# A change to a kernel

A Trainium2 kernel in Tile. Each change is traced through the code before it is run; then its result is given, and at the end why.

## The inputs

From the reference program:

~~~python
D_MODEL = 1024
BATCH = 1
SEQ = 256
DEPTH = 1
MEM_LEN = 256
CONV_W = 512
CONV_WIDTH = 3
ATT_HEADS = 8
ATT_DH = 64
ATT_W = ATT_HEADS * ATT_DH
MOBA_BLOCK = 256
MOBA_TOPK = 3
Q_CHUNK = 16
MEM_HEADS = 4
MEM_DH = 128
MEM_W = MEM_HEADS * MEM_DH
NUM_BUCKETS = 32
MAX_EXACT = NUM_BUCKETS // 2
MAX_DISTANCE = 1024
D_FF = 2816
FFN_CONV_WIDTH = 3
N_BRANCHES = 3
RMS_EPS = 1e-6
NEG = -1e30
IN_SPLITS = [CONV_W, CONV_W, CONV_W, ATT_W, ATT_W, ATT_W, MEM_W, D_MODEL, D_MODEL, D_MODEL]
IN_COLS = sum(IN_SPLITS)
IN_OFFSETS = list(np.cumsum(IN_SPLITS)[:-1])
kernel_name = "hybrid_conv_moba_mem_gated_block"
_drawn_inputs = setup_inputs
def setup_inputs(seed: int = 0) -> dict:
    key = jax.random.key(seed)
    ks = jax.random.split(key, 20)
    def nrm(k, shape, scale):
        return jax.random.normal(k, shape, jnp.float32) * scale
    def gain(k):
        return 1.0 + nrm(k, (DEPTH, D_MODEL), 0.05)
    return {
        "x": nrm(ks[0], (BATCH, SEQ, D_MODEL), 1.0),
        "mem": nrm(ks[1], (BATCH, MEM_LEN, D_MODEL), 1.0),
        "rel_bias": nrm(ks[2], (NUM_BUCKETS, ATT_HEADS), 0.5),
        "g_pre_mix": gain(ks[3]),
        "g_post_mix": gain(ks[4]),
        "g_pre_ffn": gain(ks[5]),
        "g_post_ffn": gain(ks[6]),
        "g_mem": gain(ks[7]),
        "w_in": nrm(ks[8], (DEPTH, D_MODEL, IN_COLS), D_MODEL ** -0.5),
        "b_gate": nrm(ks[9], (DEPTH, N_BRANCHES * D_MODEL), 0.01),
        "conv_mix_w": nrm(ks[10], (DEPTH, CONV_WIDTH, CONV_W), CONV_WIDTH ** -0.5),
        "w_conv_out": nrm(ks[11], (DEPTH, CONV_W, D_MODEL), CONV_W ** -0.5),
        "w_attn_out": nrm(ks[12], (DEPTH, ATT_W, D_MODEL), ATT_W ** -0.5),
        "w_mem_kv": nrm(ks[13], (DEPTH, D_MODEL, 2 * MEM_W), D_MODEL ** -0.5),
        "w_mem_out": nrm(ks[14], (DEPTH, MEM_W, D_MODEL), MEM_W ** -0.5),
        "w_out": nrm(ks[15], (DEPTH, D_MODEL, D_MODEL), D_MODEL ** -0.5),
        "w_up": nrm(ks[16], (DEPTH, D_MODEL, 2 * D_FF), D_MODEL ** -0.5),
        "ffn_conv_w": nrm(ks[17], (DEPTH, FFN_CONV_WIDTH, 2 * D_FF), FFN_CONV_WIDTH ** -0.5),
        "ffn_conv_b": nrm(ks[18], (DEPTH, 2 * D_FF), 0.01),
        "w_down": nrm(ks[19], (DEPTH, D_FF, D_MODEL), D_FF ** -0.5),
    }
def setup_inputs(seed=0):
    import zlib
    import numpy as np
    out = dict(_drawn_inputs(seed))
    spreads = {}
    factors = {'g_mem': 8.0, 'b_gate': 8.0, 'ffn_conv_b': 6.877, 'rel_bias': 4.922}
    for name, (base, spread) in spreads.items():
        noise = np.random.default_rng([zlib.crc32(name.encode()), seed]).standard_normal(out[name].shape)
        drawn = base * np.exp(spread * noise) if base else spread * noise
        out[name] = __import__('jax').numpy.asarray(drawn.astype(out[name].dtype))
    for name, factor in factors.items():
        out[name] = (out[name] * factor).astype(out[name].dtype)
    return out
~~~

## The kernel

This version passes the check below.

~~~python
import math
from contextlib import ExitStack
import numpy as np
import concourse.bass as bass
import concourse.tile as tile
from concourse import mybir
from concourse._compat import with_exitstack
from concourse.masks import make_identity
F32 = mybir.dt.float32
F32R = mybir.dt.float32r
BF16 = mybir.dt.bfloat16
AF = mybir.ActivationFunctionType
ALU = mybir.AluOpType
AX = mybir.AxisListType
PSUM = bass.MemoryType.PSUM
P = 128
D = 1024
S = 256
KT = D // P
NT = S // P
H = 8
DH = 64
HM = 4
CW = 512
DFF = 2816
NFB = DFF // P
NB = 32
NEG = -1e30
EPS = 1e-6
TOEP = 384
WARM = 14
YB = 6
def rel_bucket_table():
    dist = 255 - np.arange(TOEP)
    n = np.maximum(dist, 0)
    nf = np.maximum(n, NB // 2).astype(np.float32)
    large = NB // 2 + (np.log(nf / np.float32(NB // 2)) / np.float32(math.log(1024 / (NB // 2)))
                       * np.float32(NB - NB // 2)).astype(np.int32)
    bucket = np.where(n < NB // 2, n, np.minimum(large, NB - 1))
    table = np.zeros((NB + 1, TOEP), np.float32)
    table[bucket, np.arange(TOEP)] = 1.0
    table[:, dist < 0] = 0.0
    table[NB, dist < 0] = NEG
    return table
@with_exitstack
def trunk(ctx, tc, x, mem, rel_bias, g_pre_mix, g_post_mix, g_pre_ffn, g_post_ffn, g_mem, w_in, b_gate,
          conv_mix_w, w_conv_out, w_attn_out, w_mem_kv, w_mem_out, w_out, w_up, ffn_conv_w, ffn_conv_b,
          w_down, buckets, out):
    nc = tc.nc
    const = ctx.enter_context(tc.tile_pool(name="const", bufs=1))
    sb = ctx.enter_context(tc.tile_pool(name="sb", bufs=1))
    wp = ctx.enter_context(tc.tile_pool(name="wp", bufs=1))
    wk = ctx.enter_context(tc.tile_pool(name="wk", bufs=2))
    ps = ctx.enter_context(tc.tile_pool(name="ps", bufs=4, space=PSUM))
    dr = ctx.enter_context(tc.tile_pool(name="dr", bufs=1, space=bass.MemoryType.DRAM))
    def tok(t):
        return slice(t * P, (t + 1) * P)
    def f32(ap):
        return ap.bitcast(F32)
    def bank(name="mm"):
        return ps.tile([P, 512], F32, tag="mm", name=name, bufs=4)
    def acc(name):
        return [ps.tile([P, 512], F32, tag="acc", name=f"{name}{i}", bufs=4) for i in range(2)]
    x_sb = sb.tile([P, NT, D], F32, tag="x", name="x_sb")
    m_sb = sb.tile([P, NT, D], F32, tag="E", name="m_sb")
    def load_tokens(dst, src, c):
        nc.sync.dma_start(dst[:, :, c:c + 512], src[:, c:c + 512].rearrange("(t p) c -> p t c", p=P))
    load_tokens(m_sb, mem, 0)
    misc = sb.tile([P, 1024], F32, tag="z", name="misc")
    rows, rows1, rows2, bk = misc[:8, :P], misc[:52, 896:], misc[:, P:3 * P].rearrange("p (a b) -> p a b", b=P), misc[:NB + 1, 512:512 + TOEP]
    nc.scalar.dma_start(rows[:8], g_mem.rearrange("a (n p) -> (a n) p", p=P))
    rb = const.tile([NB + 1, H], F32, name="rb")
    warm = wk.tile([P, 512], BF16, tag="junk", name="warm", bufs=1)
    ident = const.tile([P, P], F32, name="ident")
    ones = const.tile([P, P], F32, name="ones")
    mhalf = const.tile([P, 1], F32, name="mhalf")
    nc.vector.memset(warm, 0.0)
    nc.vector.memset(ones, 1.0)
    nc.vector.memset(mhalf, -0.5)
    nc.vector.memset(rb, 1.0)
    make_identity(nc, ident)
    nc.gpsimd.dma_start(rb[:NB], rel_bias)
    nc.gpsimd.dma_start(bk, buckets)
    nc.gpsimd.dma_start(rows2[:88, 0], ffn_conv_w[0:2, :].rearrange("a (n p) -> (a n) p", p=P))
    nc.gpsimd.dma_start(rows2[:44, 1], ffn_conv_w[2:3, :].rearrange("a (n p) -> (a n) p", p=P))
    nc.gpsimd.dma_start(rows2[44:88, 1], ffn_conv_b.rearrange("a (n p) -> (a n) p", p=P))
    NCH = DFF // 256
    grans, pieces = [], []
    def plan_cols(w, c0, n):
        kt = w.shape[0] // P
        step = 1024 // kt
        for c in range(c0, c0 + n, 256):
            m = min(256, n)
            grans.append((w[:, c:c + m].rearrange("(k p) c -> p k c", p=P), kt, m))
            for b in range(0, m, step):
                pieces.append((len(grans) - 1, slice(0, kt), slice(b, b + step)))
    def plan_ktiles(w, c0, n, per=None):
        per = per or 2048 // n
        step = 1024 // n
        for k in range(0, w.shape[0] // P, per):
            grans.append((w[k * P:(k + per) * P, c0:c0 + n].rearrange("(k p) c -> p k c", p=P), per, n))
            for b in range(0, per, step):
                pieces.append((len(grans) - 1, slice(b, b + step), slice(0, n)))
    for k in (0, 1):
        grans.append((w_mem_kv[tok(k), 512:].rearrange("(k p) c -> p k c", p=P), 1, 512))
        pieces.append((k, slice(0, 1), slice(0, 512)))
    plan_ktiles(w_mem_kv[256:], 512, 512, 2)
    plan_cols(w_mem_kv, 0, 512)
    plan_ktiles(w_in, 2560, 512)
    for c0 in (1536, 2048, 3072, 512, 1024, 0):
        plan_cols(w_in, c0, 512)
    merges = ["g00 y00 g01 g02 y01", "g10 y10 g11 y11 g12 y02 y12"]
    merges += [f"g{q}0 y{q}0 g{q}1 y{q}1 g{q}2 y{q}2" for q in (2, 3)]
    merges = [(m[0], int(m[1]), int(m[2])) for m in " ".join(merges).split()]
    for what, q, n in merges:
        if what == "g":
            plan_cols(w_in, 3584 + n * D + q * 256, 256)
        else:
            plan_cols((w_conv_out, w_attn_out, w_mem_out)[n], q * 256, 256)
    plan_ktiles(w_out, 0, D)
    downs = []
    for c in range(NCH + 1):
        if c < NCH:
            plan_cols(w_up, DFF + c * 256, 256)
            plan_cols(w_up, c * 256, 256)
        if c:
            plan_ktiles(w_down[(c - 1) * 256:c * 256], 0, D)
    RAWS, PARTS, AHEAD = 3, 5, 3
    raws, parts = [], []
    used, freed = 0, 0
    def load_until(n):
        while len(raws) < min(n, len(grans)):
            view, a, b = grans[len(raws)]
            raw = wp.tile([P, 2048], F32, tag="raw", name="raw", bufs=RAWS)
            v = raw[:, :a * b].rearrange("p (a b) -> p a b", b=b)
            nc.sync.dma_start(v, view)
            raws.append(v)
    def split_until(n):
        while len(parts) < min(n, len(pieces), freed + PARTS):
            g, ra, rb_ = pieces[len(parts)]
            load_until(g + RAWS)
            v = raws[g][:, ra, rb_]
            n_ = v.shape[2]
            size = v.shape[1] * n_
            hi = wp.tile([P, 1024], F32R, tag="wh", name="wh", bufs=PARTS)[:, :size].rearrange("p (a b) -> p a b", b=n_)
            lo = wp.tile([P, 1024], F32R, tag="wl", name="wl", bufs=PARTS)[:, :size].rearrange("p (a b) -> p a b", b=n_)
            nc.scalar.activation(hi, v, AF.Copy)
            nc.vector.tensor_tensor(lo, v, f32(hi), ALU.subtract)
            parts.append((hi, lo))
    def weights(hold=False):
        nonlocal used, freed
        if not hold:
            freed = used
        split_until(used + 1 + AHEAD)
        used += 1
        return parts[used - 1]
    def mm_cols(dst, wh, wl, ah, al):
        kt = wh.shape[1]
        for k in range(kt):
            nc.tensor.matmul(dst, wh[:, k], ah[:, k], start=(k == 0), stop=False)
            nc.tensor.matmul(dst, wh[:, k], al[:, k], start=False, stop=False)
            nc.tensor.matmul(dst, wl[:, k], ah[:, k], start=False, stop=(k == kt - 1))
    def mm_ktile(dsts, wh, wl, ah, al, first, last):
        for a, w in ((ah, wh), (ah, wl), (al, wh)):
            for d, c in dsts:
                nc.tensor.matmul(d, a, w[:, c:c + 512], start=(first and w is wh and a is ah),
                                 stop=(last and a is al))
    def mm3(dst, a, b, first=True, last=True):
        for n, (i, j) in enumerate(((0, 0), (0, 1), (1, 0))):
            nc.tensor.matmul(dst, a[i], b[j], start=(first and n == 0), stop=(last and n == 2))
    def hilo(hi, lo, src, scale=1.0):
        nc.scalar.activation(hi, src, AF.Copy, scale=scale)
        if isinstance(scale, float) and scale == 1.0:
            nc.vector.tensor_tensor(lo, src, f32(hi), ALU.subtract)
        else:
            nc.vector.scalar_tensor_tensor(lo, src, scale, f32(hi), op0=ALU.mult, op1=ALU.subtract)
    def small(name, n=1):
        return wk.tile([P, n], F32, tag=f"small{n}", name=name, bufs=8)
    def square(src, ss):
        junk = wk.tile([P, 512], F32, tag="junk", name="junk", bufs=1)
        nc.scalar.activation(junk[:, :src.shape[-1]], src, AF.Square, scale=D ** -0.5, accum_out=ss)
    def rstd_of(parts_, name):
        ms = small("ms")
        if len(parts_) == 2:
            nc.vector.tensor_scalar(ms, parts_[0], parts_[1], EPS, op0=ALU.add, op1=ALU.add)
        else:
            nc.vector.tensor_scalar(ms, parts_[0], EPS, None, op0=ALU.add)
        r = small(name)
        nc.gpsimd.tensor_tensor(r, ms, mhalf, op=ALU.pow)
        return r
    def rstd_full(src, name):
        ss = small("ss", 2)
        for i in range(2):
            square(src[:, i * 512:(i + 1) * 512], ss[:, i:i + 1])
        return rstd_of([ss[:, 0:1], ss[:, 1:2]], name)
    def spread(rs, name):
        dg = wk.tile([P, NT, P], F32, tag="dg", name="dg", bufs=1)
        for t in range(NT):
            nc.vector.tensor_scalar_mul(dg[:, t], ident, rs[t])
        p = bank("sp")
        for t in range(NT):
            nc.tensor.matmul(p[:, t * P:(t + 1) * P], ones, dg[:, t], start=True, stop=True)
        r = const.tile([P, S], F32, name=name)
        nc.vector.tensor_copy(r, p[:, :S])
        return r
    def two(p):
        return p.rearrange("p (b s) -> p b s", s=S)
    def twice(r):
        return r[:, None, :].broadcast_to([P, 2, S])
    def transpose_pair(dst, src, g, k):
        p = bank("tp")
        for kk in range(2):
            for t in range(NT):
                nc.tensor.transpose(p[:, kk * S + t * P:kk * S + (t + 1) * P],
                                    src[:, t, (k + kk) * P:(k + kk + 1) * P], ident)
        for kk in range(2):
            hilo(dst[:, 0, k + kk], dst[:, 1, k + kk], p[:, kk * S:(kk + 1) * S], g[:, k + kk:k + kk + 1])
    def blocks(nb, a, evac):
        p, wh, wl = None, None, None
        for b in range(nb):
            if wh is None:
                wh, wl = weights()
                at = 0
            if b % 2 == 0:
                p = bank("ft")
            mm_cols(p[:, (b % 2) * S:(b % 2 + 1) * S], wh[:, :, at:at + P], wl[:, :, at:at + P], a[:, 0], a[:, 1])
            at += P
            if at == wh.shape[2]:
                wh = None
            if b % 2:
                evac(b - 1, p)
            yield
    def run(gen):
        for _ in gen:
            pass
    def to_parts(dst, scale=1.0):
        return lambda b, p: hilo(dst[:, 0, b:b + 2], dst[:, 1, b:b + 2], two(p), scale)
    load_until(1)
    load_tokens(m_sb, mem, 512)
    load_until(3)
    load_tokens(x_sb, x, 0)
    load_tokens(x_sb, x, 512)
    r0 = 0
    for src, n in ((g_pre_mix, 8), (g_pre_ffn, 8), (b_gate, 24), (conv_mix_w, 12)):
        nc.sync.dma_start(rows1[r0:r0 + n], src.rearrange("a (n p) -> (a n) p", p=P))
        r0 += n
    pw = bank("pw")
    for _ in range(WARM):
        nc.tensor.matmul(pw, warm[:, :P], warm, start=True, stop=True)
    par = const.tile([P, 60], F32, name="par")
    def params(src, c, n):
        pt = bank("pt")
        nc.tensor.transpose(pt[:, :n], src, ident[:n, :n])
        nc.vector.tensor_copy(par[:, c:c + n], pt[:, :n])
    gm, gp, gf, bg, cw = par[:, 0:8], par[:, 8:16], par[:, 16:24], par[:, 24:48], par[:, 48:60]
    bgh = const.tile([P, 24], F32, name="bgh")
    memT = sb.tile([P, 2, KT, S], F32R, tag="A", name="memT")
    mv = sb.tile([P, 2, NT, CW], F32R, tag="E", name="mv")
    pv = acc("pmv")
    def values(pv, a, k, wh, wl):
        for t in range(NT):
            mm_ktile([(pv[t], 0)], wh, wl, a[:, 0, k, tok(t)], a[:, 1, k, tok(t)], k == 0, k == KT - 1)
    params(rows, 0, 8)
    for k in range(0, KT, 2):
        transpose_pair(memT, m_sb, gm, k)
        wh, wl = weights()
        values(pv, memT, k, wh[:, 0], wl[:, 0])
        if k == 0:
            wh, wl = weights()
        values(pv, memT, k + 1, wh[:, min(k, 1)], wl[:, min(k, 1)])
    params(rows1, 8, 52)
    pb = bank("pb")
    nc.tensor.matmul(pb[:H, :TOEP], rb, bk, start=True, stop=True)
    brow = wk.tile([H, TOEP], F32, tag="e", name="brow", bufs=3)
    nc.vector.tensor_copy(brow, pb[:H, :TOEP])
    bd = dr.tile([H, P, TOEP], F32, name="bd")
    nc.gpsimd.dma_start(bd, brow[:, None, :].broadcast_to([H, P, TOEP]))
    bias = sb.tile([P, H, S], F32, tag="bias", name="bias")
    nc.gpsimd.dma_start(bias, bass.AP(tensor=bd.tensor, offset=bd.offset + 127,
                                      ap=[[TOEP - 1, P], [P * TOEP, H], [1, S]]))
    rm = [rstd_full(m_sb[:, t], "rm") for t in range(NT)]
    nc.vector.tensor_scalar_mul(bgh, bg, 0.5)
    for t in range(NT):
        hilo(mv[:, 0, t], mv[:, 1, t], pv[t], rm[t])
    rms = spread(rm, "rms")
    mk = sb.tile([P, 2, HM, S], F32R, tag="mk", name="mk")
    def mk_evac(b, p):
        y = wk.tile([P, 2, S], F32, tag="y", name="y", bufs=YB)
        nc.vector.tensor_tensor(y, two(p), twice(rms), ALU.mult)
        hilo(mk[:, 0, b:b + 2], mk[:, 1, b:b + 2], y)
    gen = blocks(4, memT, mk_evac)
    next(gen)
    xn = sb.tile([P, NT, D], F32, tag="G", name="xn")
    for t in range(NT):
        nc.vector.tensor_scalar_mul(xn[:, t], x_sb[:, t], rstd_full(x_sb[:, t], "rx"))
    next(gen)
    hT = sb.tile([P, 2, KT, S], F32R, tag="B", name="hT")
    for k in range(0, KT, 4):
        for kk in range(k, k + 4, 2):
            transpose_pair(hT, xn, gp, kk)
        next(gen, None)
    run(gen)
    vp = sb.tile([P, 2, NT, H, P], F32R, tag="A", name="vp")
    nc.gpsimd.memset(f32(vp), 0.0)
    pv = acc("pv")
    for k in range(0, KT, 2):
        wh, wl = weights()
        for j in range(2):
            values(pv, hT, k + j, wh[:, j], wl[:, j])
    for t in range(NT):
        for j in range(2):
            src = pv[t].rearrange("p (h j d) -> p h j d", j=2, d=DH)[:, :, j]
            hilo(vp[:, 0, t, j::2, j * DH:(j + 1) * DH], vp[:, 1, t, j::2, j * DH:(j + 1) * DH], src)
    qk = sb.tile([P, 2, 2, 4, S], F32R, tag="C", name="qk")
    qT, kT = qk[:, 0], qk[:, 1]
    run(blocks(4, hT, to_parts(qT, DH ** -0.5)))
    run(blocks(4, hT, to_parts(kT)))
    fw = const.tile([P, 2, 4 * NFB], F32, name="fw")
    for i in range(2):
        pt = bank("pt")
        nc.tensor.transpose(pt[:, :88], rows2[:88, i], ident[:88, :88])
        nc.vector.tensor_copy(fw[:, i], pt[:, :88])
    qm = sb.tile([P, 2, HM, S], F32R, tag="qm", name="qm")
    oT = sb.tile([P, 2, 4, S], F32R, tag="G", name="oT")
    omT = sb.tile([P, 2, HM, S], F32R, tag="bias", name="omT")
    pos = [None]
    def softmax_tail(e, segs, mx, src, scale):
        neg = small("neg", 2)
        nc.vector.tensor_scalar_mul(neg, mx, -scale)
        sm = small("sm", 2)
        for i, c in enumerate(segs):
            nc.scalar.activation(e[:, c], src[:, c], AF.Exp, bias=neg[:, i:i + 1], scale=scale, accum_out=sm[:, i:i + 1])
        rc = small("rc", 2)
        nc.vector.reciprocal(rc, sm)
        for i, c in enumerate(segs):
            nc.vector.tensor_scalar_mul(e[:, c], e[:, c], rc[:, i:i + 1])
    def attend(h):
        pair, r = h // 2, slice((h % 2) * DH, (h % 2 + 1) * DH)
        sc, pp = acc("at")
        segs = (slice(0, P), slice(P, TOEP))
        for i, c in enumerate(segs):
            mm3(sc[:, c], qT[r, :, pair, tok(i)].rearrange("p a s -> a p s"), kT[r, :, pair, :(i + 1) * P].rearrange(
                "p a s -> a p s"))
        e = wk.tile([P, 512], F32, tag="e", name="e", bufs=3)
        mx = small("mx", 2)
        for i, c in enumerate(segs):
            nc.vector.tensor_tensor_reduce(e[:, c], sc[:, c], bias[:, h, (1 - i) * P:], 1.0, -3e38, ALU.add, ALU.max,
                                           mx[:, i:i + 1])
        softmax_tail(e, segs, mx, e, 1.0)
        yield
        for c in range(0, TOEP, P):
            nc.tensor.transpose(pp[:, c:c + P], e[:, c:c + P], ident)
        pT = wk.tile([P, 2, 512], F32R, tag="pT", name="pT", bufs=2)
        hilo(pT[:, 0, :TOEP], pT[:, 1, :TOEP], pp[:, :TOEP])
        yield
        if h % 2 == 0:
            pos[0] = bank("po")
        po = pos[0]
        mm3(po[:, :S], [vp[:, a, 0, h] for a in range(2)], [pT[:, b, :S] for b in range(2)], h % 2 == 0, False)
        mm3(po[:, P:S], [vp[:, a, 1, h] for a in range(2)], [pT[:, b, S:TOEP] for b in range(2)], False, h % 2 == 1)
        if h % 2:
            hilo(oT[:, 0, pair], oT[:, 1, pair], po[:, :S])
        yield
    def attend_mem(h):
        sc, pp = acc("at")
        segs = (slice(0, S), slice(S, 2 * S))
        for i, c in enumerate(segs):
            mm3(sc[:, c], [qm[:, a, h, tok(i)] for a in range(2)], [mk[:, b, h] for b in range(2)])
        mx = small("mx", 2)
        nc.vector.tensor_reduce(mx, two(sc), axis=AX.X, op=ALU.max)
        e = wk.tile([P, 512], F32, tag="e", name="e", bufs=3)
        softmax_tail(e, segs, mx, sc, P ** -0.5)
        yield
        for m in range(NT):
            for i in range(NT):
                nc.tensor.transpose(pp[:, m * S + i * P:m * S + (i + 1) * P], e[:, i * S + m * P:i * S + (m + 1) * P],
                                    ident)
        pT = wk.tile([P, 2, 512], F32R, tag="pT", name="pT", bufs=2)
        hilo(pT[:, 0], pT[:, 1], pp)
        yield
        po = bank("po")
        for m in range(NT):
            mm3(po[:, :S], [mv[:, a, m, h * P:(h + 1) * P] for a in range(2)],
                [pT[:, b, m * S:(m + 1) * S] for b in range(2)], m == 0, m == NT - 1)
        hilo(omT[:, 0, h], omT[:, 1, h], po[:, :S])
        yield
    z = sb.tile([P, 4, S], F32, tag="z", name="z")
    cT = sb.tile([P, 2, 4, S], F32R, tag="cT", name="cT")
    def conv_tail(t, src, w0, w1):
        nc.vector.scalar_tensor_tensor(t[:, 1:], src[:, :S - 1], w1, t[:, 1:], op0=ALU.mult, op1=ALU.add)
        nc.vector.scalar_tensor_tensor(t[:, 2:], src[:, :S - 2], w0, t[:, 2:], op0=ALU.mult, op1=ALU.add)
    def conv_evac(b, p):
        y = wk.tile([P, 2, S], F32, tag="y", name="y", bufs=YB)
        for i in range(2):
            nc.scalar.activation(y[:, i], z[:, b + i], AF.Copy, scale=cw[:, 8 + b + i:9 + b + i])
            conv_tail(y[:, i], z[:, b + i], cw[:, b + i:b + i + 1], cw[:, 4 + b + i:5 + b + i])
        nc.vector.tensor_tensor(y, two(p), y, ALU.mult)
        hilo(cT[:, 0, b:b + 2], cT[:, 1, b:b + 2], y)
    merged = {}
    def gate(q, n):
        sg = wk.tile([P, 2 * S], F32, tag="y", name="sg", bufs=YB)
        merged[q, n] = sg
        def evac(b, p):
            for i in range(2):
                c = 8 * n + 2 * q + i
                nc.scalar.activation(sg[:, i * S:(i + 1) * S], p[:, i * S:(i + 1) * S], AF.Tanh, scale=0.5,
                                     bias=bgh[:, c:c + 1])
        return blocks(2, hT, evac)
    def branch(q, n):
        def evac(b, p):
            sg, total = merged[q, n], merged[q, 0]
            nc.vector.scalar_tensor_tensor(sg, sg, 1.0, p, op0=ALU.add, op1=ALU.mult)
            if n:
                nc.vector.tensor_tensor(total, total, sg, ALU.add)
            if n == 2:
                mg = merged["mg"]
                hilo(mg[:, 0, 2 * q:2 * q + 2], mg[:, 1, 2 * q:2 * q + 2], two(total), 0.5)
        return blocks(2, (cT, oT, omT)[n], evac)
    def fill():
        yield from blocks(4, hT, to_parts(qm))
        yield from blocks(4, hT, lambda b, p: nc.scalar.activation(z[:, b:b + 2], two(p), AF.Copy))
        yield from blocks(4, hT, lambda b, p: nc.vector.tensor_tensor(z[:, b:b + 2], two(p), z[:, b:b + 2], ALU.mult))
        yield from blocks(4, hT, conv_evac)
        merged["mg"] = sb.tile([P, 2, KT, S], F32R, tag="C", name="mg")
        for what, q, n in merges:
            yield from (gate if what == "g" else branch)(q, n)
    filler = fill()
    heads = [attend(h) for h in range(H)] + [attend_mem(h) for h in range(HM)]
    next(heads[0])
    for i, it in enumerate(heads):
        next(filler)
        next(filler)
        next(it)
        if i + 1 < len(heads):
            next(heads[i + 1])
        next(filler)
        next(it)
    run(filler)
    mg = merged["mg"]
    gains = sb.tile([P, 2, D], F32, tag="cT", name="gains")
    nc.scalar.dma_start(gains[:, 0], g_post_mix.broadcast_to([P, D]))
    nc.scalar.dma_start(gains[:, 1], g_post_ffn.broadcast_to([P, D]))
    HALVES = ((0, slice(0, 512)), (1, slice(512, D)))
    def post_norm(p, res, gain, dst, name, wait=None):
        ss = small("ss", 2)
        y = wk.tile([P, D], F32, tag="pT", name="yo", bufs=2)
        for i, c in HALVES:
            square(p[i], ss[:, i:i + 1])
            nc.vector.tensor_tensor(y[:, c], p[i], gain[:, c], ALU.mult)
        r = rstd_of([ss[:, 0:1], ss[:, 1:2]], name)
        for i, c in HALVES:
            nc.vector.scalar_tensor_tensor(dst[:, c], y[:, c], r, res[:, c], op0=ALU.mult, op1=ALU.add)
            if wait:
                wait(i, c)
    po = [acc("po0"), acc("po1")]
    held = []
    def down_tile(p, a, ktiles_, n, by_half=False):
        for cs in ((0,), (512,)) if by_half else ((0, 512),):
            for k, ah, al, wh, wl in ktiles_:
                mm_ktile([(p[c // 512], c) for c in cs], wh, wl, ah, al, k == 0, k == n - 1)
    def parts_of(a, k, j, t, w):
        return (k, a[:, 0, j, tok(t)], a[:, 1, j, tok(t)], w[0][:, 0], w[1][:, 0])
    for k in range(KT):
        w = weights(hold=k > KT - 4)
        if k < KT - 4:
            for t in range(NT):
                down_tile(po[t], mg, [parts_of(mg, k, k, t, w)], KT)
        else:
            held.append((k, w))
            if k < KT - 2:
                down_tile(po[0], mg, [parts_of(mg, k, k, 0, w)], KT)
    down_tile(po[0], mg, [parts_of(mg, k, k, 0, w) for k, w in held[2:]], KT, True)
    x1 = sb.tile([P, NT, D], F32, tag="qm", name="x1")
    post_norm(po[0], x_sb[:, 0], gains[:, 0], x1[:, 0], "ro")
    r2 = [rstd_full(x1[:, 0], "r2")]
    down_tile(po[1], mg, [parts_of(mg, k, k, 1, w) for k, w in held[:2]], KT)
    down_tile(po[1], mg, [parts_of(mg, k, k, 1, w) for k, w in held[2:]], KT, True)
    h2T = sb.tile([P, 2, KT, S], F32R, tag="B", name="h2T")
    post_norm(po[1], x_sb[:, 1], gains[:, 0], x1[:, 1], "ro")
    for k in range(0, KT, 2):
        transpose_pair(h2T, x1, gf, k)
    r2.append(rstd_full(x1[:, 1], "r2"))
    r2s = spread(r2, "r2s")
    pf = [acc("pf0"), acc("pf1")]
    def up(c):
        res = []
        for half in (1, 0):
            u = wk.tile([P, 2 * S], F32, tag="y", name="u", bufs=YB)
            res.append(u)
            def evac(b, p):
                v = wk.tile([P, 2, S], F32, tag="y", name="v", bufs=YB)
                nc.vector.tensor_tensor(v, two(p), twice(r2s), ALU.mult)
                for i in range(2):
                    fb = half * NFB + 2 * c + i
                    w0, w1 = fw[:, 0, fb:fb + 1], fw[:, 0, 2 * NFB + fb:2 * NFB + fb + 1]
                    w2, bb = fw[:, 1, fb:fb + 1], fw[:, 1, 2 * NFB + fb:2 * NFB + fb + 1]
                    d = u[:, i * S:(i + 1) * S]
                    nc.scalar.activation(d, v[:, i], AF.Identity, bias=bb, scale=w2)
                    conv_tail(d, v[:, i], w0, w1)
            run(blocks(2, h2T, evac))
        g, a = res
        nc.scalar.activation(a, a, AF.Gelu_apprx_tanh)
        nc.vector.tensor_tensor(a, a, g, ALU.mult)
        f = sb.tile([P, 2, 2, S], F32R, tag=("mk", "z", "bias")[c % 3], name="f")
        hilo(f[:, 0], f[:, 1], two(a))
        return f
    fs, held = [], []
    for c in range(NCH + 1):
        if c < NCH:
            fs.append(up(c))
        if c == 0:
            continue
        f = fs[c - 1]
        for j in range(2):
            w = weights(hold=(c == NCH and j == 1))
            k = 2 * (c - 1) + j
            if c < NCH:
                for t in range(NT):
                    down_tile(pf[t], f, [parts_of(f, k, j, t, w)], NFB)
            else:
                held.append((k, j, w))
    y_out = sb.tile([P, NT, D], F32, tag="G", name="y_out")
    for t in range(NT):
        down_tile(pf[t], f, [parts_of(f, k, j, t, w) for k, j, w in held], NFB, True)
    for t in range(NT):
        post_norm(pf[t], x1[:, t], gains[:, 1], y_out[:, t], "rf",
                  lambda i, c: nc.sync.dma_start(out[tok(t), c], y_out[:, t, c]))
_FLAT = ("g_pre_mix", "g_post_mix", "g_pre_ffn", "g_post_ffn", "g_mem", "b_gate", "ffn_conv_b")
_NAMES = ("x", "mem", "rel_bias", "g_pre_mix", "g_post_mix", "g_pre_ffn", "g_post_ffn", "g_mem", "w_in", "b_gate",
          "conv_mix_w", "w_conv_out", "w_attn_out", "w_mem_kv", "w_mem_out", "w_out", "w_up", "ffn_conv_w",
          "ffn_conv_b", "w_down")
def kernel(**inputs):
    import concourse.bacc as bacc
    from concourse.bass_utils import run_bass_kernel_spmd
    nc = bacc.Bacc("TRN2", target_bir_lowering=False, num_devices=1)
    arrays, args = {}, []
    for name in _NAMES + ("buckets",):
        if name == "buckets":
            a = rel_bucket_table()
        else:
            a = np.asarray(inputs[name])
            if name not in _FLAT and name != "rel_bias":
                a = a[0]
        a = np.ascontiguousarray(a)
        arrays[f"in_{name}_dram"] = a
        args.append(nc.dram_tensor(f"in_{name}_dram", a.shape, mybir.dt.from_np(a.dtype), kind="ExternalInput").ap())
    out = nc.dram_tensor("out_0_dram", (S, D), F32, kind="ExternalOutput").ap()
    with tile.TileContext(nc, schedule_with_timeline_sim=True) as tc:
        trunk(tc, *args, out)
    r = run_bass_kernel_spmd(nc, [arrays], core_ids=[0])
    return r.results[0]["out_0_dram"].reshape(1, S, D)
~~~

## The check

Each version is built for the chip and then run in the instruction-level simulator with its race detector on. The run must end, and the outputs must be finite and agree with the reference within bounds. A version can fail by a data race, a semaphore race, a deadlock, NaN or inf, wrong values, a read of memory that it has not written, or a refusal by the build. The simulator fills memory that was never written with NaN and refuses most reads of bytes that still belong to an earlier tile. Tile gives a tile its slot at its first write; tiles of one tag take their slots in the order in which the code first writes them, while other ready work may be reordered; a deadlock over slots is found when the kernel is built. The race detector takes semaphore waits and drains, with what follows from them, as order. Queue order serves between TensorE's matmuls and transposes, except in the row-tile case below; on another engine it does not order a compute instruction's write after an earlier compute instruction's read, whatever the distance. It also counts as data races, when nothing orders them, two engines on one PSUM bank and 32-partition quadrant, reads included; two matmuls from different row tiles of one tiling mode into one bank and quadrant; and two Pool instructions in which different Q7 cores both read or both write the same 16 partitions, the cores being counted from each operand's start partition. A wait on an engine's compute instruction covers its earlier compute instructions. Most reads of SBUF or PSUM bytes last written under another tensor's name are refused, padding included.

## Change 1, to the kernel above

~~~diff
--- before.py
+++ after.py
@@ -86,23 +86,23 @@
     nc.gpsimd.dma_start(rows2[44:88, 1], ffn_conv_b.rearrange("a (n p) -> (a n) p", p=P))
     NCH = DFF // 256
     grans, pieces = [], []
-    def plan_cols(w, c0, n):
+    def plan_cols(w, c0, n, name=None):
         kt = w.shape[0] // P
-        step = 1024 // kt
+        step = min(1024 // kt, n)
         for c in range(c0, c0 + n, 256):
             m = min(256, n)
-            grans.append((w[:, c:c + m].rearrange("(k p) c -> p k c", p=P), kt, m))
+            grans.append((w[:, c:c + m].rearrange("(k p) c -> p k c", p=P), kt, m, name))
             for b in range(0, m, step):
                 pieces.append((len(grans) - 1, slice(0, kt), slice(b, b + step)))
     def plan_ktiles(w, c0, n, per=None):
         per = per or 2048 // n
         step = 1024 // n
         for k in range(0, w.shape[0] // P, per):
-            grans.append((w[k * P:(k + per) * P, c0:c0 + n].rearrange("(k p) c -> p k c", p=P), per, n))
+            grans.append((w[k * P:(k + per) * P, c0:c0 + n].rearrange("(k p) c -> p k c", p=P), per, n, None))
             for b in range(0, per, step):
                 pieces.append((len(grans) - 1, slice(b, b + step), slice(0, n)))
     for k in (0, 1):
-        grans.append((w_mem_kv[tok(k), 512:].rearrange("(k p) c -> p k c", p=P), 1, 512))
+        grans.append((w_mem_kv[tok(k), 512:].rearrange("(k p) c -> p k c", p=P), 1, 512, None))
         pieces.append((k, slice(0, 1), slice(0, 512)))
     plan_ktiles(w_mem_kv[256:], 512, 512, 2)
     plan_cols(w_mem_kv, 0, 512)
@@ -121,29 +121,42 @@
     downs = []
     for c in range(NCH + 1):
         if c < NCH:
-            plan_cols(w_up, DFF + c * 256, 256)
-            plan_cols(w_up, c * 256, 256)
+            step = 256 if c < NCH - 1 else P
+            for c0 in range(c * 256, c * 256 + 256, step):
+                plan_cols(w_up, DFF + c0, step, "w_up")
+                plan_cols(w_up, c0, step, "w_up")
         if c:
             plan_ktiles(w_down[(c - 1) * 256:c * 256], 0, D)
     RAWS, PARTS, AHEAD = 3, 5, 3
     raws, parts = [], []
     used, freed = 0, 0
+    first_up = next(i for i, (g, _, _) in enumerate(pieces) if grans[g][3] == "w_up")
+    extra = dict(zip(range(first_up, first_up + 3), ("A", "A", "E")))
+    extra_tiles = {}
+    def part_tiles(i):
+        if i not in extra:
+            return [wp.tile([P, 1024], F32R, tag=tag, name=tag, bufs=PARTS) for tag in ("wh", "wl")]
+        tag = extra[i]
+        if tag not in extra_tiles:
+            extra_tiles[tag] = [sb.tile([P, 2 if tag == "E" else 4, 1024], F32R, tag=tag, name="wx"), 0]
+        t, n = extra_tiles[tag]
+        extra_tiles[tag][1] += 2
+        return [t[:, n], t[:, n + 1]]
     def load_until(n):
         while len(raws) < min(n, len(grans)):
-            view, a, b = grans[len(raws)]
+            view, a, b, _ = grans[len(raws)]
             raw = wp.tile([P, 2048], F32, tag="raw", name="raw", bufs=RAWS)
             v = raw[:, :a * b].rearrange("p (a b) -> p a b", b=b)
             nc.sync.dma_start(v, view)
             raws.append(v)
     def split_until(n):
-        while len(parts) < min(n, len(pieces), freed + PARTS):
+        while len(parts) < min(n, len(pieces)) and sum(i not in extra for i in range(freed, len(parts))) < PARTS:
             g, ra, rb_ = pieces[len(parts)]
             load_until(g + RAWS)
             v = raws[g][:, ra, rb_]
             n_ = v.shape[2]
             size = v.shape[1] * n_
-            hi = wp.tile([P, 1024], F32R, tag="wh", name="wh", bufs=PARTS)[:, :size].rearrange("p (a b) -> p a b", b=n_)
-            lo = wp.tile([P, 1024], F32R, tag="wl", name="wl", bufs=PARTS)[:, :size].rearrange("p (a b) -> p a b", b=n_)
+            hi, lo = (w[:, :size].rearrange("p (a b) -> p a b", b=n_) for w in part_tiles(len(parts)))
             nc.scalar.activation(hi, v, AF.Copy)
             nc.vector.tensor_tensor(lo, v, f32(hi), ALU.subtract)
             parts.append((hi, lo))
@@ -176,23 +189,19 @@
             nc.vector.scalar_tensor_tensor(lo, src, scale, f32(hi), op0=ALU.mult, op1=ALU.subtract)
     def small(name, n=1):
         return wk.tile([P, n], F32, tag=f"small{n}", name=name, bufs=8)
-    def square(src, ss):
-        junk = wk.tile([P, 512], F32, tag="junk", name="junk", bufs=1)
-        nc.scalar.activation(junk[:, :src.shape[-1]], src, AF.Square, scale=D ** -0.5, accum_out=ss)
-    def rstd_of(parts_, name):
-        ms = small("ms")
-        if len(parts_) == 2:
-            nc.vector.tensor_scalar(ms, parts_[0], parts_[1], EPS, op0=ALU.add, op1=ALU.add)
-        else:
-            nc.vector.tensor_scalar(ms, parts_[0], EPS, None, op0=ALU.add)
-        r = small(name)
+    def mean_square(srcs, name):
+        ss = [small("ss") for _ in srcs]
+        for src, q in zip(srcs, ss):
+            junk = wk.tile([P, 512], F32, tag="junk", name="junk", bufs=1)
+            nc.scalar.activation(junk, src, AF.Square, scale=D ** -0.5, accum_out=q)
+            yield
+        se, ms, r = small("se"), small("ms"), small(name)
+        nc.gpsimd.tensor_scalar(se, ss[0], EPS, None, op0=ALU.add)
+        nc.gpsimd.tensor_tensor(ms, ss[1], se, op=ALU.add)
         nc.gpsimd.tensor_tensor(r, ms, mhalf, op=ALU.pow)
-        return r
+        yield r
     def rstd_full(src, name):
-        ss = small("ss", 2)
-        for i in range(2):
-            square(src[:, i * 512:(i + 1) * 512], ss[:, i:i + 1])
-        return rstd_of([ss[:, 0:1], ss[:, 1:2]], name)
+        return list(mean_square([src[:, :512], src[:, 512:]], name))[-1]
     def spread(rs, name):
         dg = wk.tile([P, NT, P], F32, tag="dg", name="dg", bufs=1)
         for t in range(NT):
@@ -227,8 +236,8 @@
             at += P
             if at == wh.shape[2]:
                 wh = None
-            if b % 2:
-                evac(b - 1, p)
+            if b % 2 or b == nb - 1:
+                evac(b - b % 2, p)
             yield
     def run(gen):
         for _ in gen:
@@ -442,19 +451,19 @@
     nc.scalar.dma_start(gains[:, 1], g_post_ffn.broadcast_to([P, D]))
     HALVES = ((0, slice(0, 512)), (1, slice(512, D)))
     def post_norm(p, res, gain, dst, name, wait=None):
-        ss = small("ss", 2)
         y = wk.tile([P, D], F32, tag="pT", name="yo", bufs=2)
+        steps = mean_square(p, name)
         for i, c in HALVES:
-            square(p[i], ss[:, i:i + 1])
+            next(steps)
             nc.vector.tensor_tensor(y[:, c], p[i], gain[:, c], ALU.mult)
-        r = rstd_of([ss[:, 0:1], ss[:, 1:2]], name)
+        r = next(steps)
         for i, c in HALVES:
             nc.vector.scalar_tensor_tensor(dst[:, c], y[:, c], r, res[:, c], op0=ALU.mult, op1=ALU.add)
             if wait:
                 wait(i, c)
     po = [acc("po0"), acc("po1")]
     held = []
-    def down_tile(p, a, ktiles_, n, by_half=False):
+    def down_tile(p, ktiles_, n, by_half=False):
         for cs in ((0,), (512,)) if by_half else ((0, 512),):
             for k, ah, al, wh, wl in ktiles_:
                 mm_ktile([(p[c // 512], c) for c in cs], wh, wl, ah, al, k == 0, k == n - 1)
@@ -464,67 +473,81 @@
         w = weights(hold=k > KT - 4)
         if k < KT - 4:
             for t in range(NT):
-                down_tile(po[t], mg, [parts_of(mg, k, k, t, w)], KT)
+                down_tile(po[t], [parts_of(mg, k, k, t, w)], KT)
         else:
             held.append((k, w))
             if k < KT - 2:
-                down_tile(po[0], mg, [parts_of(mg, k, k, 0, w)], KT)
-    down_tile(po[0], mg, [parts_of(mg, k, k, 0, w) for k, w in held[2:]], KT, True)
+                down_tile(po[0], [parts_of(mg, k, k, 0, w)], KT)
+    down_tile(po[0], [parts_of(mg, k, k, 0, w) for k, w in held[2:]], KT, True)
+    split_until(first_up + 3)
     x1 = sb.tile([P, NT, D], F32, tag="qm", name="x1")
     post_norm(po[0], x_sb[:, 0], gains[:, 0], x1[:, 0], "ro")
     r2 = [rstd_full(x1[:, 0], "r2")]
-    down_tile(po[1], mg, [parts_of(mg, k, k, 1, w) for k, w in held[:2]], KT)
-    down_tile(po[1], mg, [parts_of(mg, k, k, 1, w) for k, w in held[2:]], KT, True)
+    down_tile(po[1], [parts_of(mg, k, k, 1, w) for k, w in held[:2]], KT)
+    down_tile(po[1], [parts_of(mg, k, k, 1, w) for k, w in held[2:]], KT, True)
     h2T = sb.tile([P, 2, KT, S], F32R, tag="B", name="h2T")
+    tps = [bank("tp") for _ in range(0, KT, 2)]
+    def turn(t, k):
+        nc.tensor.transpose(tps[k // 2][:, k % 2 * S + t * P:k % 2 * S + (t + 1) * P], x1[:, t, k * P:(k + 1) * P], ident)
+    for k in range(KT):
+        turn(0, k)
     post_norm(po[1], x_sb[:, 1], gains[:, 0], x1[:, 1], "ro")
-    for k in range(0, KT, 2):
-        transpose_pair(h2T, x1, gf, k)
+    for k in range(KT):
+        turn(1, k)
+        hilo(h2T[:, 0, k], h2T[:, 1, k], tps[k // 2][:, k % 2 * S:(k % 2 + 1) * S], gf[:, k:k + 1])
     r2.append(rstd_full(x1[:, 1], "r2"))
-    r2s = spread(r2, "r2s")
+    r2s = []
     pf = [acc("pf0"), acc("pf1")]
-    def up(c):
+    def up(c, f, b0):
+        n = len(f)
         res = []
         for half in (1, 0):
-            u = wk.tile([P, 2 * S], F32, tag="y", name="u", bufs=YB)
+            u = wk.tile([P, 2 * S], F32, tag="y", name="u", bufs=YB)[:, :n * S]
             res.append(u)
             def evac(b, p):
-                v = wk.tile([P, 2, S], F32, tag="y", name="v", bufs=YB)
-                nc.vector.tensor_tensor(v, two(p), twice(r2s), ALU.mult)
-                for i in range(2):
-                    fb = half * NFB + 2 * c + i
+                v = wk.tile([P, 2, S], F32, tag="y", name="v", bufs=YB)[:, :n]
+                if not r2s:
+                    r2s.append(spread(r2, "r2s"))
+                nc.vector.tensor_tensor(v, two(p)[:, :n], twice(r2s[0])[:, :n], ALU.mult)
+                for i in range(n):
+                    fb = half * NFB + 2 * c + b0 + i
                     w0, w1 = fw[:, 0, fb:fb + 1], fw[:, 0, 2 * NFB + fb:2 * NFB + fb + 1]
                     w2, bb = fw[:, 1, fb:fb + 1], fw[:, 1, 2 * NFB + fb:2 * NFB + fb + 1]
                     d = u[:, i * S:(i + 1) * S]
                     nc.scalar.activation(d, v[:, i], AF.Identity, bias=bb, scale=w2)
                     conv_tail(d, v[:, i], w0, w1)
-            run(blocks(2, h2T, evac))
+            run(blocks(n, h2T, evac))
         g, a = res
         nc.scalar.activation(a, a, AF.Gelu_apprx_tanh)
         nc.vector.tensor_tensor(a, a, g, ALU.mult)
+        for i in range(n):
+            hilo(f[i][:, 0], f[i][:, 1], a[:, i * S:(i + 1) * S])
+    f = None
+    for c in range(NCH - 1):
+        last_f = f
         f = sb.tile([P, 2, 2, S], F32R, tag=("mk", "z", "bias")[c % 3], name="f")
-        hilo(f[:, 0], f[:, 1], two(a))
-        return f
-    fs, held = [], []
-    for c in range(NCH + 1):
-        if c < NCH:
-            fs.append(up(c))
-        if c == 0:
-            continue
-        f = fs[c - 1]
-        for j in range(2):
-            w = weights(hold=(c == NCH and j == 1))
-            k = 2 * (c - 1) + j
-            if c < NCH:
-                for t in range(NT):
-                    down_tile(pf[t], f, [parts_of(f, k, j, t, w)], NFB)
-            else:
-                held.append((k, j, w))
+        up(c, [f[:, :, j] for j in range(2)], 0)
+        for j in range(2 if c else 0):
+            w = weights()
+            for t in range(NT):
+                down_tile(pf[t], [parts_of(last_f, 2 * c - 2 + j, j, t, w)], NFB)
+    fs = [f[:, :, j] for j in range(2)]
+    for j in range(2):
+        fs.append(sb.tile([P, 2, S], F32R, tag=("z", "bias")[j], name="f"))
+        up(NCH - 1, fs[-1:], j)
+    with tc.manual_schedule(engines={mybir.EngineType.PE}):
+        ws = [weights(hold=j > 0) for j in range(4)]
+        def last(t, js, by_half):
+            down_tile(pf[t], [(NFB - 4 + j, fs[j][:, 0, tok(t)], fs[j][:, 1, tok(t)], ws[j][0][:, 0], ws[j][1][:, 0])
+                              for j in js], NFB, by_half)
+        for t in range(NT):
+            last(t, range(2), False)
+            last(t, range(2, 4), t == 1)
     y_out = sb.tile([P, NT, D], F32, tag="G", name="y_out")
-    for t in range(NT):
-        down_tile(pf[t], f, [parts_of(f, k, j, t, w) for k, j, w in held], NFB, True)
-    for t in range(NT):
-        post_norm(pf[t], x1[:, t], gains[:, 1], y_out[:, t], "rf",
-                  lambda i, c: nc.sync.dma_start(out[tok(t), c], y_out[:, t, c]))
+    with tc.manual_schedule():
+        for t in range(NT):
+            post_norm(pf[t], x1[:, t], gains[:, 1], y_out[:, t], "rf",
+                      lambda i, c: nc.sync.dma_start(out[tok(t), c], y_out[:, t, c]))
 _FLAT = ("g_pre_mix", "g_post_mix", "g_pre_ffn", "g_post_ffn", "g_mem", "b_gate", "ffn_conv_b")
 _NAMES = ("x", "mem", "rel_bias", "g_pre_mix", "g_post_mix", "g_pre_ffn", "g_post_ffn", "g_mem", "w_in", "b_gate",
           "conv_mix_w", "w_conv_out", "w_attn_out", "w_mem_kv", "w_mem_out", "w_out", "w_up", "ffn_conv_w",
~~~

### Trace

1. Hunks in order.
- Planning: granules gain a name; `step = min(1024 // kt, n)`.
- `w_up` chunk 10 is planned in 128-column granules; three pieces move to `wx` tiles on `sb` tags "A", "A", "E"; new `split_until` condition.
- `mean_square` replaces `square`/`rstd_of`: five "small1" tiles per call, two adds on Pool.
- `blocks` also evacuates at `b == nb - 1`.
- `post_norm` steps the generator; `down_tile` loses an argument.
- Tail: four `tps` banks ("mm"), `spread` moved into `evac`, `up` takes lists, `f` tags change, two `manual_schedule` blocks.

2. Does the plan match consumption? For w_in, kt=8 and step stays 128; for the branch weights, kt=4 and step stays 256. For n=128: m=128, one piece of 8×128. Plan: up0, then up c and down c−1 for c=1..9, then gate 20, value 20, gate 21, value 21, down 9, down 10. Code: `up(c)` followed by `range(2 if c else 0)` downs for c=0..9, then `up(10, …, 0)` and `up(10, …, 1)`, each `for half in (1, 0)`, then four `weights`. The two sequences agree piece for piece.

3. Splitting around `first_up`. Call W the first w_out piece; w_out has 8 pieces, so first_up=W+8. At k=4: freed=W+4, split through W+7. At k=5, 6, 7 (hold): targets W+9, W+10, W+11; the non-extra count from W+4 stays 4 < 5, so W+8, W+9, W+10 are split into `wx`. `split_until(first_up + 3)` then does nothing. The first `weights()` of `up(0)` splits first_up+3 into "wh"/"wl", beside at most four held tiles: 5 of 5. Raw tiles: splitting piece W+10 (granule G+1) loads G+3, which needs the slot of G, whose two pieces are already split. No cycle there.

4. Are the `wx` tiles legal and written before use? Tag "A": 4×1024×4 = 16 KiB, equal to `memT` and `vp`. Tag "E": 2×1024×4 = 8 KiB, equal to `m_sb` and `mv`. Neither tag grows. `vp` is last read in `attend(7)`, `mv` in `attend_mem(3)`, both traced before the w_out loop. Each slice has size 8×128 = 1024 and is wholly written by `activation(hi, …)` or `tensor_tensor(lo, …)` before `mm_cols` reads it. Rows 0–3 of the "A" tile serve two pieces, rows 0–1 of the "E" tile one.

5. Can "small1" (bufs=8) run out? Sequence near the FFN: "ro" takes tiles 1–5, `r2[0]` is tile 10, "ro" takes 11–15, `r2[1]` is tile 20. Tile 10 stays live until `spread`, which also needs tile 20. Tile hands slots out from a free pool, and `ss`, `se`, `ms` end as soon as the next Pool op reads them. At tile 20 the live set is tile 10 plus at most five. At the start: `rm[0]`, `rm[1]` and one "rx" call make seven. Both fit in eight. Strict rotation would put tile 18 on tile 10's slot; the free pool is what avoids that.

6. The Pool chain. `se = ss[0] + EPS`, `ms = ss[1] + se`, `r = ms ** -0.5` is the same sum as before. Operands are fp32 [128,1] SBUF tiles, so Pool touches no PSUM. The Trainium skill, "GPSIMD Engine Reference", warns that consecutive Pool instructions are no barrier between cores. Here every operand starts at partition 0, so core k reads what core k wrote, and Tile tracks the read-after-write on `se` and `ms`. The form `tensor_scalar(…, EPS, None, op0=ALU.add)` sat in a branch never taken before; its builder is not printed. In `post_norm` two `next(steps)` emit the squares and the third returns `r`.

7. The `tps` banks. `turn(0, k)` for k=0..7 writes banks 0–3 at columns 0 or 256, taking all four "mm" slots. Between the two turn loops, `post_norm(po[1])` uses "acc", "pT", "junk" and "small1", never "mm", so nothing waits on a fifth slot. `turn(1, 0)` fills columns 128–255, and `hilo` reads 0–255. `turn(1, 1)` fills 384–511 of the same bank. The Trainium skill, "PSUM — Partial Sum Buffer", says a starting matmul clears bits and not data, so the earlier transposes survive. It also warns that two engines on one bank collide even at different columns. These accesses lie within one tile, where Tile serialises same-bank pairs of engines. For k=7 the read of 256–511 in bank 3 was written by both turns.

8. `spread` inside `evac`. Order on "mm": `tps`×4, first "ft", "sp", next "ft". The first "ft" needs `h2T`, whose writes release the `tps`. "sp" needs a second slot while "ft" is live, and three are free. `r2[1]` is traced before it. `r2s` is filled once and read as `r2s[0]` afterwards.

9. `up` indices. c=0, n=2: fb = 22, 23, then 0, 1. c=5: 32, 33, then 10, 11. Last chunk, n=1: b0=0 gives 42 and 20, b0=1 gives 43 and 21, matching columns DFF+2560/2560 and DFF+2688/2688. `blocks(1)` writes `p[:, 0:256]` and calls `evac(0, p)`, which reads `two(p)[:, :1]` only; `u` and `v` are cut to the same width, so no unwritten half is read. For even nb the new condition changes nothing.

10. `f` tags and k. c=7 "z", c=8 "bias", c=9 "mk". f7 is consumed in trip 8 (k=14, 15), f8 in trip 9 (k=16, 17), both before the new "z" and "bias" tiles are written. `fs` = f9[0], f9[1], block 20, block 21 against k=18..21 and the four last w_down pieces. `start` falls at k=0 (c=1, j=0) and `stop` at k=21 in each of the four `pf` banks; each bank holds one group. `pf` takes the "acc" slots after the `post_norm` reads of `po`.

11. The manual blocks. With N pieces, the last `up` has split through N−2; `weights(hold=False)` at j=0 splits N−1 on ACT and DVE inside the PE block, with N−4..N−2 live and five slots. The program order for PE is t=0 (k=18..21) then t=1, all inputs traced earlier. The final block runs squares, products, Pool chain and stores in dependency order, with two `yo` tiles in two "pT" slots. The definition of `manual_schedule` is not printed, and the Trainium skill does not say.

12. Weighing. No printed line gives a fault. The riskiest new access is the `hilo` read of a `tps` bank next to `turn(1, k+1)`, closed by both lying in one tile under Tile's bank tracking. Next comes the long life of `r2[0]` in "small1", closed by the live count of six. The residue is the unprinted `manual_schedule` and the Pool `tensor_scalar` form, which would show as a build refusal or deadlock. The version is expected to pass.

Verdict before the run: it passes the check (chance of passing: 66 in 100).

### Result

The version passed the check.

## Why change 1 passed

A near version deadlocked:

~~~text
DeadlockException: Deadlock detected!
Tile f_4963 (needed by I-5036, InstActivation from kernel.py::185) is waiting for a slot of tag 'mk' of pool 'sb' (bufs=1); all of that tag's slots are held by f_4707.
If the tiles on a line above must be live at the same time, raise bufs= for their tag or give some of them another tag.
  line 571, in kernel: with tile.TileContext(nc, schedule_with_timeline_sim=True) as tc:
~~~

From that version to this one:

~~~diff
--- before.py
+++ after.py
@@ -534,5 +534,5 @@
     fs = [f[:, :, j] for j in range(2)]
     for j in range(2):
-        fs.append(sb.tile([P, 2, S], F32R, tag=("bias", "mk")[j], name="f"))
+        fs.append(sb.tile([P, 2, S], F32R, tag=("z", "bias")[j], name="f"))
         up(NCH - 1, fs[-1:], j)
     with tc.manual_schedule(engines={mybir.EngineType.PE}):
~~~

The change keeps chunk 9's `f` alive longer than before. `fs = [f[:, :, j] for j in range(2)]` carries it into the final `last` calls, and its tag is `("mk", "z", "bias")[9 % 3]`, which is "mk". Pool `sb` has `bufs=1`, so a tag holds one live tile. With that one slot, and with PE reading blocks 20 and 21 for t=0 before its last read of chunk 9's tile, the two new tiles for blocks 20 and 21 must avoid "mk". `tag=("z", "bias")[j]` does so. "z" was last held by chunk 7, read in trip c=8 (k=14, 15). "bias" was last held by chunk 8, read in trip c=9 (k=16, 17). Neither read needs the new tiles.

The near version used `("bias", "mk")[j]`, which put block 21 on "mk". The message states the rule: f_4963, needed by activation I-5036, waits for the slot of 'mk', held by f_4707. These are likely block 21's `f`, first written in `hilo`, and chunk 9's `f`. The code gives the cycle. Chunk 9's tile is freed only after `last(t, range(2), False)` for t=1. That call follows `last(t, range(2, 4), t == 1)` for t=0, which reads block 21. `manual_schedule` on PE likely fixes that order; its definition is not printed, and the case without it is not run. The build found the deadlock, so no program resulted.

On a chip. No chip run of this version is shown, and a pass in the simulator leaves that open.

The trace in hindsight. Step 10 decided it: it placed chunk 9 on "mk" and showed "z" and "bias" released in trips 8 and 9. Step 12 still ranked the `tps` banks and "small1" as the riskiest places and left out the `f` tags, where the near version deadlocked. Step 11 rested on the unprinted `manual_schedule`, step 6 on the unprinted Pool `tensor_scalar` builder, and step 5 on slots coming from a free pool. The pass settles the first two for the build and simulator: both forms are accepted. It shows that "small1" did not deadlock, but not which slot tile 18 took. The only read of tile 10 is `tensor_scalar_mul(dg[:, t], ident, rs[t])` for t=0, which does not need tile 20, so step 5 overstated the need for the free pool.

To carry over. When a change lengthens a tile's life or adds tiles to a tag of a `bufs=1` pool, name the tag's previous holder and check that its last read needs nothing from the new tile, including through an order fixed on one engine.
